# FFN fast gate/up block: direct PSUM half-folding, fourth weight operand's low part by accumulating DMA, spare tile reused for the partial product, DMA latency estimate retuned

A Trainium2 kernel in Tile, reviewed for correctness before it was run.

## The reference

~~~python
import jax
import jax.numpy as jnp
from jax import lax
import numpy as np
D_MODEL = 1024
BATCH = 1
SEQ = 512
DEPTH = 2
CHUNK = 64
HEAD_DIM = 64
N_HEADS_A = 8
N_IDX_HEADS = 8
D_IDX = 64
TOPK_MAX = 256
Q_BLOCK = 128
N_HEADS_B = 8
N_PAST_CHUNKS = 8
BAND = (N_PAST_CHUNKS + 1) * CHUNK
REL_LO = -(CHUNK - 1)
REL_HI = 256
N_REL = REL_HI - REL_LO + 1
ROT_DIM = HEAD_DIM // 4
ROPE_THETA = 500000.0
D_FF = -(-8 * D_MODEL // (3 * 256)) * 256
EPS = 1e-6
W_A = N_HEADS_A * HEAD_DIM
W_B = N_HEADS_B * HEAD_DIM
INDEX_SCALE = (D_IDX ** -0.5) * (N_IDX_HEADS ** -0.5)
IN_SIZES = (W_A, HEAD_DIM, HEAD_DIM, N_IDX_HEADS * D_IDX, D_IDX, N_IDX_HEADS,
            W_B, W_B, W_B, D_MODEL, D_MODEL)
D_IN = sum(IN_SIZES)
kernel_name = 'chunk_causal_hybrid_dsa_band_attention_block'
def rms_norm(x, g):
    xf = x.astype(jnp.float32)
    y = xf * lax.rsqrt(jnp.mean(xf * xf, axis=-1, keepdims=True) + EPS)
    return (y * g.astype(jnp.float32)).astype(x.dtype)
def rope_tables(positions):
    inv_freq = ROPE_THETA ** (-jnp.arange(0, ROT_DIM, 2, dtype=jnp.float32) / ROT_DIM)
    ang = positions.astype(jnp.float32)[..., None] * inv_freq
    return jnp.cos(ang)[:, :, None, :], jnp.sin(ang)[:, :, None, :]
def partial_rope(x, cos, sin):
    half = ROT_DIM // 2
    xr = x[..., :ROT_DIM].astype(jnp.float32)
    x1, x2 = xr[..., :half], xr[..., half:]
    rot = jnp.concatenate([x1 * cos - x2 * sin, x2 * cos + x1 * sin], axis=-1)
    return jnp.concatenate([rot.astype(x.dtype), x[..., ROT_DIM:]], axis=-1)
def to_blocks(a, size):
    b, s = a.shape[:2]
    return a.reshape(b, s // size, size, *a.shape[2:]).swapaxes(0, 1)
def from_blocks(a):
    n, b, size = a.shape[:3]
    return a.swapaxes(0, 1).reshape(b, n * size, *a.shape[3:])
def split_cols(z):
    offs, acc = [], 0
    for w in IN_SIZES[:-1]:
        acc += w
        offs.append(acc)
    return jnp.split(z, offs, axis=-1)
def sparse_indexed_attention(q, k, v, q_idx, k_idx, w_idx):
    s_len = q.shape[1]
    top_k = min(TOPK_MAX, s_len // 4)
    key_pos = jnp.arange(s_len)
    def block(args):
        qb, qib, wb, bid = args
        t = bid * Q_BLOCK + jnp.arange(Q_BLOCK)
        limit = (t // CHUNK + 1) * CHUNK
        admissible = key_pos[None, :] < limit[:, None]
        logits = jnp.einsum('bqhd,bsd->bqhs', qib, k_idx).astype(jnp.float32)
        score = jnp.einsum('bqh,bqhs->bqs', wb.astype(jnp.float32), jax.nn.relu(logits)) * INDEX_SCALE
        score = jnp.where(admissible[None], score, -jnp.inf)
        _, sel = lax.top_k(score, top_k)
        valid = sel < limit[None, :, None]
        kg = jax.vmap(lambda kb, ib: kb[ib])(k, sel)
        vg = jax.vmap(lambda vb, ib: vb[ib])(v, sel)
        s = jnp.einsum('bqhd,bqkd->bqhk', qb, kg).astype(jnp.float32) * (HEAD_DIM ** -0.5)
        s = jnp.where(valid[:, :, None, :], s, -jnp.inf)
        p = jax.nn.softmax(s, axis=-1).astype(vg.dtype)
        return jnp.einsum('bqhk,bqkd->bqhd', p, vg)
    n_blk = s_len // Q_BLOCK
    out = lax.map(block, (to_blocks(q, Q_BLOCK), to_blocks(q_idx, Q_BLOCK),
                          to_blocks(w_idx, Q_BLOCK), jnp.arange(n_blk)))
    return from_blocks(out)
def chunked_band_attention(q, k, v, rel_bias):
    s_len = q.shape[1]
    pad = N_PAST_CHUNKS * CHUNK
    kp = jnp.pad(k, ((0, 0), (pad, 0), (0, 0), (0, 0)))
    vp = jnp.pad(v, ((0, 0), (pad, 0), (0, 0), (0, 0)))
    i = jnp.arange(CHUNK)[:, None]
    j = jnp.arange(BAND)
    rel = jnp.clip(i - j[None, :] + pad, REL_LO, REL_HI) - REL_LO
    bias = rel_bias[:, rel].astype(jnp.float32)
    def chunk(args):
        qc, c = args
        kb = lax.dynamic_slice_in_dim(kp, c * CHUNK, BAND, axis=1)
        vb = lax.dynamic_slice_in_dim(vp, c * CHUNK, BAND, axis=1)
        valid = j >= (N_PAST_CHUNKS - c) * CHUNK
        s = jnp.einsum('bqhd,bkhd->bhqk', qc, kb).astype(jnp.float32) * (HEAD_DIM ** -0.5) + bias[None]
        s = jnp.where(valid[None, None, None, :], s, -jnp.inf)
        p = jax.nn.softmax(s, axis=-1).astype(vb.dtype)
        return jnp.einsum('bhqk,bkhd->bqhd', p, vb)
    out = lax.map(chunk, (to_blocks(q, CHUNK), jnp.arange(s_len // CHUNK)))
    return from_blocks(out)
def setup_inputs(seed: int = 0) -> dict:
    key = jax.random.key(seed)
    ks = jax.random.split(key, 20)
    f32 = jnp.float32
    D = D_MODEL
    nrm = lambda k, shape, scale: jax.random.normal(k, shape, f32) * scale
    x = nrm(ks[0], (BATCH, SEQ, D), 1.0)
    c = nrm(ks[1], (BATCH, D), 1.0)
    offset = jax.random.randint(ks[2], (BATCH, 1), 0, 4096, dtype=jnp.int32)
    positions = (offset + jnp.arange(SEQ, dtype=jnp.int32)[None, :]).astype(jnp.int32)
    return {
        'x': x,
        'c': c,
        'positions': positions,
        'w_ada': nrm(ks[3], (DEPTH, D, 6 * D), 0.5 * D ** -0.5),
        'b_ada': nrm(ks[4], (DEPTH, 6 * D), 0.02),
        'g_mix': 1.0 + nrm(ks[5], (DEPTH, D), 0.02),
        'w_in': nrm(ks[6], (DEPTH, D, D_IN), D ** -0.5),
        'b_in': nrm(ks[7], (DEPTH, D_IN), 0.02),
        'qn_a': 1.0 + nrm(ks[8], (DEPTH, HEAD_DIM), 0.02),
        'kn_a': 1.0 + nrm(ks[9], (DEPTH, HEAD_DIM), 0.02),
        'qn_b': 1.0 + nrm(ks[10], (DEPTH, HEAD_DIM), 0.02),
        'kn_b': 1.0 + nrm(ks[11], (DEPTH, HEAD_DIM), 0.02),
        'rel_bias': nrm(ks[12], (DEPTH, N_HEADS_B, N_REL), 0.1),
        'w_oa': nrm(ks[13], (DEPTH, W_A, D), W_A ** -0.5),
        'w_ob': nrm(ks[14], (DEPTH, W_B, D), W_B ** -0.5),
        'w_out': nrm(ks[15], (DEPTH, D, D), D ** -0.5),
        'g_ffn': 1.0 + nrm(ks[16], (DEPTH, D), 0.02),
        'w_gu': nrm(ks[17], (DEPTH, D, 2 * D_FF), D ** -0.5),
        'w_down': nrm(ks[18], (DEPTH, D_FF, D), D_FF ** -0.5),
    }
def reference(x, c, positions, w_ada, b_ada, g_mix, w_in, b_in, qn_a, kn_a, qn_b, kn_b,
              rel_bias, w_oa, w_ob, w_out, g_ffn, w_gu, w_down):
    b, s_len, _ = x.shape
    cos, sin = rope_tables(positions)
    c_act = jax.nn.silu(c)
    for l in range(DEPTH):
        mod = c_act @ w_ada[l] + b_ada[l]
        sh_m, sc_m, gt_m, sh_f, sc_f, gt_f = jnp.split(mod, 6, axis=-1)
        h = rms_norm(x, g_mix[l]) * (1.0 + sc_m[:, None]) + sh_m[:, None]
        z = h @ w_in[l] + b_in[l]
        qa, ka, va, qi, ki, wi, qb, kb, vb, ga, gb = split_cols(z)
        qa = partial_rope(rms_norm(qa.reshape(b, s_len, N_HEADS_A, HEAD_DIM), qn_a[l]), cos, sin)
        ka = partial_rope(rms_norm(ka.reshape(b, s_len, 1, HEAD_DIM), kn_a[l]), cos, sin)[:, :, 0]
        qi = partial_rope(qi.reshape(b, s_len, N_IDX_HEADS, D_IDX), cos, sin)
        ki = partial_rope(ki.reshape(b, s_len, 1, D_IDX), cos, sin)[:, :, 0]
        y_a = sparse_indexed_attention(qa, ka, va, qi, ki, wi).reshape(b, s_len, W_A) @ w_oa[l]
        qb = rms_norm(qb.reshape(b, s_len, N_HEADS_B, HEAD_DIM), qn_b[l])
        kb = rms_norm(kb.reshape(b, s_len, N_HEADS_B, HEAD_DIM), kn_b[l])
        vb = vb.reshape(b, s_len, N_HEADS_B, HEAD_DIM)
        y_b = chunked_band_attention(qb, kb, vb, rel_bias[l]).reshape(b, s_len, W_B) @ w_ob[l]
        merged = jax.nn.sigmoid(ga) * y_a + jax.nn.sigmoid(gb) * y_b
        x = x + gt_m[:, None] * (merged @ w_out[l])
        h2 = rms_norm(x, g_ffn[l]) * (1.0 + sc_f[:, None]) + sh_f[:, None]
        gate, up = jnp.split(h2 @ w_gu[l], 2, axis=-1)
        x = x + gt_f[:, None] * ((jax.nn.silu(gate) * up) @ w_down[l])
    return x
_drawn_inputs = setup_inputs
def setup_inputs(seed=0):
    import zlib
    import numpy as np
    out = dict(_drawn_inputs(seed))
    spreads = {}
    factors = {'g_mix': 8.0,
     'b_in': 6.628,
     'qn_a': 8.0,
     'kn_a': 8.0,
     'qn_b': 8.0,
     'kn_b': 8.0,
     'rel_bias': 8.0,
     'g_ffn': 6.64}
    for name, (base, spread) in spreads.items():
        noise = np.random.default_rng([zlib.crc32(name.encode()), seed]).standard_normal(out[name].shape)
        drawn = base * np.exp(spread * noise) if base else spread * noise
        out[name] = jnp.asarray(drawn.astype(out[name].dtype))
    for name, factor in factors.items():
        out[name] = (out[name] * factor).astype(out[name].dtype)
    return out
~~~

## The kernel before

This version passed the check below.

Parts that the change does not touch are left out, as marked.

~~~python
import bisect
import heapq
from contextlib import ExitStack
import numpy as np
import concourse.bass as bass
import concourse.tile as tile
from concourse import mybir
from concourse._compat import with_exitstack
F32 = mybir.dt.float32
F32R = mybir.dt.float32r
I32 = mybir.dt.int32
AF = mybir.ActivationFunctionType
OP = mybir.AluOpType
AX = mybir.AxisListType
D = 1024
L = 512
DEPTH = 2
KC = D // 128
TB = L // 128
FF = 2816
FC = FF // 128
H = 8
HD = 64
EPS = 1e-6
NEG = -1e30
TOPK = 128
RSQRT_SEED = float(0x5F3759DF)
INDEX_SCALE = (64 ** -0.5) * (8 ** -0.5)
INV_FREQ = [1.0, 0.1939227432012558, 0.03760603070259094, 0.007292664609849453, 0.0014142135623842478,
            0.00027424818836152554, 5.3182957344688475e-05, 1.0313385246263351e-05]
INV_2PI = 0.15915494309189535
MAGIC = 12582912.0
PI_A = 6.28125
PI_B = 0.00193500518798828125
PI_C = 3.0199160665e-07
PI_MAX = 3.1415925
ADA_ORDER = ("sh_m", "sc_m", "gt_m", "sh_f", "sc_f", "gt_f")
TUNE = {
# ... lines 39 to 64 left out
GEOM = {}
# ... lines 66 to 131 left out
class StandIn(View):
# ... lines 133 to 145 left out
    def get(self):
        if self.made is None:
            self.made = self.pool.tile(*self.args, **self.kw)
# ... lines 149 to 152 left out
class Program:
# ... lines 154 to 177 left out
    def add(self, eng, method, args, kw):
# ... lines 179 to 195 left out
        if method == "dma_start":
            w = (writes + reads)[0]
            n.nbytes = 4 * w.v.size
            if w.tile.tag == "wa":
                n.kind = "ada" if self.kept else "sum"
            elif w.tile.tag in ("relw", "kA", "bias"):
                n.kind = "table"
            elif "accum_op" in kw and w.tile.tag not in ("wl", "wr"):
                n.kind = "sum_on"
            elif reads:
                n.kind = "copy"
# ... lines 207 to 231 left out
    def order(self):
# ... lines 233 to 249 left out
        for n in nodes:
            if n.eng == "SP":
                if n.kind == "copy":
                    continue
                if len(loads) >= EARLY:
                    n.after.add(loads[-EARLY])
                if n.kind not in ("ada", "sum"):
                    loads.append(n.i)
        ends = {}
# ... lines 259 to 290 left out
        while len(out) < len(nodes):
# ... lines 292 to 298 left out
            for e in self.eng:
# ... lines 300 to 333 left out
                if n.nbytes:
# ... lines 335 to 337 left out
                    else:
                        dma = max(dma, t + 1.7) + n.nbytes / 340e3
                        n.done = dma + (LATE.get(n.kind, 2.3) if e == "POOL" else LATE.get(n.kind, 0.6))
                else:
                    n.done = t + extra + n.lat
                free[e] = t + extra + n.busy
                heapq.heappush(events, free[e])
                if e == "POOL" and n.port:
                    port = max(port, free[e])
                out.append(i)
                for b in ends.get(i, ()):
                    b.left -= 1
                    b.freed = max(b.freed, n.done)
                    if not b.left:
                        spaces[b.key].append((b.freed + HOP, b.at))
                        heapq.heappush(events, b.freed + HOP)
                for s, data in n.succ:
                    m = nodes[s]
                    if not data:
                        r = free[e] if m.eng == e else t
                    elif m.eng == e:
                        r = free[e] if e == "PE" else n.done
                    else:
                        r = n.done + HOP + (MARGIN if m.eng == "PE" else 0.0)
                    m.ready = max(m.ready, r)
                    m.left -= 1
                    if not m.left:
                        heapq.heappush(coming, (m.ready, s))
        return out
    def issue(self):
        def real(a):
            return a.real() if isinstance(a, View) else a
        for i in self.order():
            n = self.nodes[i]
            e = self.eng[n.eng]
            for method, args, kw in n.calls:
                getattr(e, method)(*[real(a) for a in args], **{k: real(a) for k, a in kw.items()})
HOP, MARGIN, COLD, EARLIEST = 0.06, 0.25, 6.5, 20.0
AHEAD = {}
LATE = {"ada": 1.3, "sum": 3.0, "table": 2.0, "sum_on": 4.0}
EARLY = 5
def cost(eng, method, writes, reads, args, kw):
    n = max(a.free() for a in writes + reads)
    if method == "dma_start":
        return (0.5 if eng == "SP" else 1.2), 2.2, False
    if eng == "PE":
        cols = args[0].free()
        if method == "transpose":
            return 0.108, 0.26, False
        if kw.get("tile_position") is not None:
            return 0.1068, 0.34, False
        passes = 2 if args[1].tile.args[1] == F32 else 1
        b = passes * max(0.1107, cols / 2400 + 0.0134)
        return b, b + 0.165, False
    on_psum = any(a.tile.psum for a in reads)
    half = 0.11 if on_psum and writes and writes[0].v.shape[0] == 64 else 0.0
    if eng == "ACT":
        b = (0.072 if on_psum else 0.095) + 0.845e-3 * n + half
        for k in ("bias", "scale"):
            if isinstance(kw.get(k), View):
                b += 0.09
                break
        if "accum_out" in kw:
            return b + 0.093, b + 0.28, False
        return b, b + 0.095, False
    if eng == "POOL":
        if n <= TB:
            return 0.33 + 0.18 * n, 0.4 + 0.18 * n, False
        return 0.3 + 2.05e-3 * n, 0.35 + 2.05e-3 * n, True
    two = method in ("tensor_tensor", "scalar_tensor_tensor")
    if method == "reciprocal":
        b = 0.14
    elif method in ("tensor_scalar", "tensor_copy", "memset"):
        b = 0.13 + 0.512e-3 * n if not on_psum else 0.06 + 1.045e-3 * n
    else:
        b = (0.06 if n > 64 else 0.1) + 1.045e-3 * n + half
    if method == "scalar_tensor_tensor" and any(a.v.shape[-1] == 1 and a.free() == 1 for a in reads) and n > 1:
        b += 0.06
    if method == "match_replace":
# ... lines 417 to 447 left out
def trunk(ctx, tc, xT_d, c_d, pos_d, wada_d, cols_d, wmisc_d, wy_d, bmisc_d, by_d, wg_d, qk16_d, relb_d, wo_d, wout_d,
          wgu_d, wdn_d, out_d):
    nc = tc.nc
    prog = Program(nc)
    V, S, G, T, Q = (prog.engine(e) for e in ("DVE", "ACT", "POOL", "PE", "SP"))
    const = ctx.enter_context(tc.tile_pool(name="const", bufs=1))
    wts = ctx.enter_context(tc.tile_pool(name="wts", bufs=3))
    work = ctx.enter_context(tc.tile_pool(name="work", bufs=2))
    small = ctx.enter_context(tc.tile_pool(name="small", bufs=4))
    psum = ctx.enter_context(tc.tile_pool(name="psum", bufs=1, space=bass.MemoryType.PSUM))
    const, wts, work, small = (prog.pool(p) for p in (const, wts, work, small))
    psum = prog.pool(psum, True)
    ctx.enter_context(tc.manual_schedule(engines={mybir.EngineType.PE, mybir.EngineType.DVE, mybir.EngineType.Activation,
                                                  mybir.EngineType.Pool, mybir.EngineType.SP}))
    WB = {"wr": TUNE["wr"], "wh": TUNE["wh"], "wl": TUNE["wl"]}
    UB = {"qA": 8, "kA": 2, "kB": 8, "qB": 4, "vb": 4, "sx": TUNE["sx"], "pt": 8, "wk": 3, "yo": 8}
    PB = {"pj": 4, "s": 2, "t": 1, "y": 1}
    spares = []
    def unit(tag, dt=F32):
        if tag == "kB":
            if not spares:
                both = work.tile([128, 2, 512], F32R, name="u_kB", tag=tag, bufs=UB[tag] // 2)
                spares.append(both[:, 1, :])
                return both[:, 0, :]
            return spares.pop()
        return work.tile([128, 512], dt, name="u_" + tag, tag=tag, bufs=UB[tag])
    def unit4(dt=F32):
        return work.tile([128, TB, 512], dt, name="u_z", tag="z", bufs=1)
    def ps(tag):
        return psum.tile([128, 512], F32, name="p_" + tag, tag=tag, bufs=PB[tag])
# ... lines 478 to 482 left out
    def sm(tag, w, bufs=4):
        return small.tile([128, w], F32, name="s_" + tag, tag=tag, bufs=bufs)
    HALF = (slice(0, 256), slice(256, 512))
    FULL = slice(0, L)
    dummy = const.tile([1, 1], F32, name="dummy")
    V.memset(dummy, 0.0)
    S.activation(dummy, dummy, AF.Silu)
    ones = const.tile([128, 128], F32, name="ones")
    V.memset(ones, 1.0)
    nhalf = const.tile([128, TB], F32, name="nhalf")
    V.memset(nhalf, -0.5)
    mask0 = const.tile([128, 128], F32, name="mask0")
    V.memset(mask0, 0.0)
    V.memset(mask0[0:64, 64:128], NEG)
    idn = const.tile([128, 128], F32, name="idn")
    G.memset(idn, 1.0)
    G.affine_select(idn, idn, pattern=[[1, 128]], compare_op=OP.is_equal, fill=0.0, base=0, channel_multiplier=-1)
    xT = const.tile([128, KC, L], F32, name="xT")
    acc = const.tile([128, L], F32, name="acc")
    cb = const.tile([128, D], F32, name="cb")
    pos = const.tile([128, TB], I32, name="pos")
    colt = const.tile([128, DEPTH, 84], F32, name="colt")
    qk16t = const.tile([128, DEPTH, 4, 16], F32, name="qk16t")
    ccol = const.tile([128, KC], F32, name="ccol")
    prog.in_order("SP")
    LANDS = ((0, 2), (2, 4), (4, 6), (6, 7), (7, 8))
    zw = unit4()
    fast0 = {8: wts.tile([128, 1024], F32, name="w_ada", tag="wa", bufs=2),
             0: wts.tile([128, 1024], F32, name="w_ada", tag="wa", bufs=2)}
# ... lines 512 to 524 left out
    for i in range(2):
        p = ps("pj")
        for j in range(4):
            T.matmul(p[:, j * 128:(j + 1) * 128], ccol[:, 4 * i + j:4 * i + j + 1].to_broadcast([128, 128]), idn,
                     start=j == 0, stop=j == 3, skip_group_check=True)
        S.activation(cb[:, i * 512:(i + 1) * 512], p, AF.Silu)
    S.activation(ccol, ccol, AF.Silu)
    def sumsq(k, c=slice(0, L)):
        if k == 0:
            S.activation(acc[:, c], xT[:, k, c], AF.Square)
        else:
            sq = unit("sx")
            S.activation(sq[:, c], xT[:, k, c], AF.Square)
            V.tensor_tensor(acc[:, c], acc[:, c], sq[:, c], op=OP.add)
    sums = [ps("s"), ps("s")]
    def to_sums(a, c, first, last):
        for i, h in enumerate(HALF):
            if c.start <= h.start < c.stop:
                for t in range(2):
                    T.matmul(sums[i][:, t * 128:(t + 1) * 128], a[:, h.start + t * 128:h.start + (t + 1) * 128], ones,
                             start=first and t == 0, stop=last, skip_group_check=True)
    for k in range(KC - 2):
        sumsq(k)
        if k % 2 == 0:
            keep_warm((4, 3, 2)[k // 2], xT[:, k, :])
    for k in range(KC - 2, KC):
        sq = unit("sx")
        for c in (FULL,) if k < KC - 1 else HALF:
            S.activation(sq[:, c], xT[:, k, c], AF.Square)
            to_sums(sq, c, k < KC - 1, k == KC - 1)
        if k < KC - 1:
            to_sums(acc, FULL, False, False)
    keep_warm(4, acc)
    C16 = const.tile([128, TB, 2, 8], F32, name="C16")
    S16 = const.tile([128, TB, 2, 8], F32, name="S16")
# ... lines 560 to 586 left out
    mod = {l: const.tile([128, 48], F32, name=f"mod{l}") for l in range(DEPTH)}
    def ada(l, blocks, ws=None):
        for i, b in enumerate(blocks):
            if ws is None:
                w = wts.tile([128, 1024], F32, name="w_ada", tag="wa", bufs=2)
# ... lines 592 to 606 left out
    def flush_ada(l, last):
        while any(x == (l, last) for x in pending):
            a, b = pending.pop(0)
            ada(a, [b])
    def tick():
        pace[1] = pace[1] + pace[0] if pending else 0.0
        while pending and pace[1] >= 1.0:
            pace[1] -= 1.0
            a, b = pending.pop(0)
            ada(a, [b])
    def weights(src, n, pool=None):
        tick()
        if apart[0]:
            apart[1] += 1
            own = apart[1] % 4 < 3
            hi = wts.tile([128, 1024], F32R, name="w_hi", tag="wh" if own else "wr", bufs=3)
            lo = wts.tile([128, 1024], F32R, name="w_lo", tag="wl" if own else "wr", bufs=3)
            G.dma_start(hi[:, :n], src)
            S.activation(lo[:, :n], hi[:, :n].bitcast(F32), AF.Copy, scale=-1.0)
            G.dma_start(lo[:, :n], src, accum_op=OP.add)
            return hi, lo
        raw = wts.tile([128, 1024], F32, name="w_raw", tag="wr", bufs=WB["wr"])
        Q.dma_start(raw[:, :n], src)
        hi = wts.tile([128, 1024], F32R, name="w_hi", tag="wh", bufs=WB["wh"])
        S.activation(hi[:, :n], raw[:, :n], AF.Copy)
        lo = wts.tile([128, 1024], F32R, name="w_lo", tag="wl", bufs=WB["wl"])
        if pool is None:
# ... lines 634 to 644 left out
    def norm_tiles():
        pairs = [work.tile([128, 2, 512], F32R, name="h_hl", tag="hh", bufs=KC) for k in range(KC)]
# ... lines 647 to 651 left out
    def norm_scale(rb, c):
# ... lines 653 to 664 left out
        yield 1.0
    def norm_apply(l, g, shn, rb, hs, ks, c, ts=None, tag="sx"):
        for k in ks:
            hi, lo = hs[k][0][:, c], hs[k][1][:, c]
# ... lines 669 to 706 left out
    def weights_in(src, n, homes):
        raw = wts.tile([128, 1024], F32, name="w_raw", tag="wr", bufs=WB["wr"])
        Q.dma_start(raw[:, :n], src)
        parts = []
        for o, tag in zip(range(0, n, 512), homes):
            c = slice(0, min(512, n - o))
            hi, lo = (work.tile([128, 512], F32R, name=t, tag=t, bufs=2) if t == "relw" else unit(t, F32R) for t in tag)
# ... lines 714 to 717 left out
    def bias(src, off, n):
        b = work.tile([128, 512], F32, name="bias", tag="bias", bufs=1)[:, 0:n]
# ... lines 720 to 769 left out
    def qk(q, k, qb, tag=None):
# ... lines 771 to 775 left out
        return p, n
    def attend(l, pairs, qs, ks, vs, add, scale, tag, out, lag, k0=None, both=False):
        items = [(pr, qb, j) for pr in range(len(pairs)) for qb in range(TB) for j in range(2)]
        sm_out, pts, late, more = {}, {}, [], []
# ... lines 780 to 845 left out
    def ada_load(k):
        for b in (8 + k, k):
# ... lines 848 to 853 left out
            if i < 2:
                blk[b] = wts.tile([128, 1024], F32, name="w_ada", tag="wa", bufs=2)
# ... lines 856 to 870 left out
    def raw_load(src, n):
        raw = wts.tile([128, 1024], F32, name="w_raw", tag="wr", bufs=WB["wr"])
        Q.dma_start(raw[:, :n], src)
        return raw
    def split(raw, n, tag=None, part=1024):
        if tag is None:
            hi = wts.tile([128, 1024], F32R, name="w_hi", tag="wh", bufs=WB["wh"])[:, :n]
            lo = wts.tile([128, 1024], F32R, name="w_lo", tag="wl", bufs=WB["wl"])[:, :n]
# ... lines 879 to 892 left out
    def half_scale(p):
# ... lines 894 to 899 left out
        return p[:, 0:256]
    def h_part(k, c, t, scale):
        hi, lo = hs[k]
        V.scalar_tensor_tensor(t[:, c], xT[:, k, c], g0[:, k:k + 1], scale, op0=OP.mult, op1=OP.mult)
# ... lines 904 to 1001 left out
    for l in range(DEPTH):
# ... lines 1003 to 1008 left out
        for i in range(2):
            cg = small.tile([128, TB, 16], F32, name=f"cg{i}", tag=f"cg{i}", bufs=1)
            sg = small.tile([128, TB, 16], F32, name=f"sg{i}", tag=f"sg{i}", bufs=1)
# ... lines 1012 to 1032 left out
        zm = small.tile([128, TB, 200], F32, name="zm", tag="zm", bufs=1)
# ... lines 1034 to 1042 left out
        wis = small.tile([128, TB, 8], F32, name="wis", tag="wis", bufs=1)
# ... lines 1044 to 1057 left out
        def indexer():
# ... lines 1059 to 1062 left out
            for qb in range(1, TB):
                wk[qb] = unit("wk")
                for h in range(H):
                    p, n = qk(qi[h], ki[0], qb, "ty"[h // 2 % 2] if h % 2 else "s")
                    r = unit("sx")
                    S.activation(r[:, :n], p[:, :n], AF.Relu)
                    if h == 0:
# ... lines 1070 to 1104 left out
        def rel(h):
            w = (unit("kA") if h // 2 % 2 else
                 work.tile([128, 512], F32, name="relw", tag="relw", bufs=TUNE["relw"]))
# ... lines 1108 to 1110 left out
        def branch_b(half):
# ... lines 1112 to 1115 left out
            def key(h):
                d = unit("sx").rearrange("p (t j d) -> p t j d", t=TB, j=2)
                V.tensor_tensor(d, z4[:, :, h:h + 1, :].to_broadcast([128, TB, 2, 64]),
                                r[:, :, h:h + 1, None].to_broadcast([128, TB, 2, 64]), op=OP.mult)
# ... lines 1120 to 1136 left out
        def qa_group():
# ... lines 1138 to 1143 left out
            rn = small.tile([128, TB, H], F32, name="rqn", tag="rqn", bufs=1)
# ... lines 1145 to 1148 left out
        def stacks_a():
            dup(0)
            yield from k_dup(dups(0), "kA", ka, 0, TUNE["st_a"][l], colA)
            k0.append(work.tile([128, 512], F32R, name="relw", tag="relw", bufs=TUNE["relw"])[:, 0:256])
# ... lines 1153 to 1157 left out
        def branch_a():
            yield from attend(l, [(2 * i, 2 * i + 1) for i in range(4)], qs, {h: ka[0] for h in range(H)},
                              lambda h, c: zm[:, c, 128:192],
                              lambda h, qb: mask0 if qb == 0 else wk[qb][:, :128 * (qb + 1)],
                              lambda h, qb: qa["r"][:, qb, h:h + 1], "yo", ya, TUNE["lag_a"][l], lambda h: k0[0], l in (1,) and "z")
        mB, ta = [], [acc] if l == 0 else []
        def out_b():
            spare[0] = True
            for n in range(8):
# ... lines 1167 to 1170 left out
                m = unit("qB" if n < 4 else "vb")
                S.activation(m, p, AF.Copy)
                mB.append(m)
        def gate(which, ns):
            spare[0] = True
            for n in ns:
# ... lines 1177 to 1179 left out
                yield from x_block(weights(wg_d[l, 8 * which + n], 1024), hs, p)
                tg = unit("sx" if which else "qA")
                S.activation(tg, p, AF.Tanh, bias=bgh[:, 8 * which + n:8 * which + n + 1], scale=0.5)
                if which:
                    V.scalar_tensor_tensor(mB[n], tg, 1.0, mB[n], op0=OP.add, op1=OP.mult)
# ... lines 1185 to 1206 left out
        for n in range(8):
# ... lines 1208 to 1214 left out
            hi, lo = (mu[j] if mu[j] is not None else unit("kB" if j < 8 else "qB", F32R) for j in (2 * n, 2 * n + 1))
            S.activation(hi, m, AF.Copy, scale=0.5)
            V.scalar_tensor_tensor(lo, m, 0.5, hi.bitcast(F32), op0=OP.mult, op1=OP.subtract)
            mg.append((hi, lo))
# ... lines 1219 to 1222 left out
        for n in range(0, 5):
            p = ps("pj")
            run(x_block(weights(wout_d[l, n], 1024), mg, p))
            residual(p, n, FULL, "gt_m")
            sumsq(n)
        ws = {5: weights(wout_d[l, 5], 1024, 0)}
# ... lines 1229 to 1240 left out
        def norm_half(g, shn, c, ks=range(KC)):
            yield from norm_scale(rb, c)
            norm_apply(l, g, shn, rb, hs, ks, c, hx)
        S.activation(dummy, mg[7][0][0:1, 0:1].bitcast(F32), AF.Silu, scale=0.0)
        hx = [unit("qA") for _ in range(KC)]
        run(out_half(HALF[0]))
# ... lines 1247 to 1257 left out
        def gate_up(fs, c):
            n = c.stop - c.start
            hc = [(a[:, c], b[:, c]) for a, b in hs]
            for f in fs:
                if f not in wgu:
                    wgu[f] = weights(wgu_d[l, f], 1024)
                p = ps("s" if f >= FC else "pj")[:, 0:n]
                yield from x_block(wgu[f], hc, p, 0.65 * n / 512)
                if f < FC:
                    sg = unit("sx")[:, 0:n]
                    S.activation(sg, p, AF.Silu)
                    sgs[f, c.start] = sg
                    a_tiles(f)
                else:
                    f -= FC
                    sg, (hi, lo) = sgs[f, c.start], aa[f]
                    V.tensor_tensor(sg, sg, p, op=OP.mult)
                    S.activation(hi[:, c], sg, AF.Copy)
                    V.tensor_tensor(lo[:, c], sg, hi[:, c].bitcast(F32), op=OP.subtract)
        b11, b21, b22 = ([h.tile[:, :, c] for h, _ in hs[k:k + 4]] for k, c in ((0, HALF[0]), (4, HALF[0]), (4, HALF[1])))
        t1, t2, t3, t4 = [], [], [], []
        def fast_operands():
            dsh = sm("dsh", 4, 1)
            V.tensor_tensor(dsh, modcol(l, "sh_f", 4, 4), modcol(l, "sh_f", 0, 4), op=OP.subtract)
            tags = ["pt"] * 7 + ["yo"] * 8 + ["kA"]
            for k in range(4):
# ... lines 1284 to 1289 left out
                V.scalar_tensor_tensor(b[:, HALF[0]], b[:, HALF[1]], sh, b[:, HALF[0]], op0=OP.subtract, op1=OP.subtract)
                for x, (u, v) in ((a, (t1, t3)), (b, (t4, t2))):
                    both = [unit(tags.pop(0), F32R) for _ in range(2)]
                    for w, c in zip(both, HALF):
                        S.activation(w[:, HALF[0]], x[:, c], AF.Copy)
                    for w, c in zip(both, HALF):
                        S.activation(w[:, HALF[1]], w[:, HALF[0]].bitcast(F32), AF.Copy, scale=-1.0)
                        G.dma_start(w[:, HALF[1]], x[:, c], accum_op=OP.add)
                    for w, y in zip(both, (u, v)):
                        y.append(w.rearrange("p (s c) -> p s c", s=2))
        zt = unit4()
        def split(hi, lo, x):
            S.activation(hi, x, AF.Copy)
            V.tensor_tensor(lo, x, hi.bitcast(F32), op=OP.subtract)
        def operand():
            return (wts.tile([128, 1024], F32R, name="w_hi", tag="wh", bufs=WB["wh"]),
                    wts.tile([128, 1024], F32R, name="w_lo", tag="wl", bufs=WB["wl"]))
        def gate_up_fast(f):
            tick()
            A, B = slice(0, 512), slice(512, 1024)
            wg = wts.tile([128, 1024], F32, name="w_raw", tag="wr", bufs=WB["wr"])
            wu = zt[:, 2 * (f % 2):2 * (f % 2) + 2, :].rearrange("p a b -> p (a b)")
            Q.dma_start(wu, wgu_d[l, FC + f])
            Q.dma_start(wg, wgu_d[l, f])
            G.dma_start(wu[:, A], wgu_d[l, FC + f][:, B], accum_op=OP.add)
            w0 = operand()
            split(w0[0][:, A], w0[1][:, A], wg[:, A])
            split(w0[0][:, B], w0[1][:, B], wg[:, B])
            V.tensor_tensor(wg[:, A], wu[:, A], wg[:, A], op=OP.add)
            w1 = operand()
            S.activation(w1[0][:, A], wg[:, A], AF.Copy, scale=-1.0)
            V.scalar_tensor_tensor(w1[1][:, A], wg[:, A], -1.0, w1[0][:, A].bitcast(F32), op0=OP.mult, op1=OP.subtract)
            split(w1[0][:, B], w1[1][:, B], wu[:, A])
            V.tensor_tensor(wg[:, B], wg[:, B], wg[:, A], op=OP.add)
            s3 = work.tile([128, 512], F32, name="bias", tag="bias", bufs=1)
            V.tensor_tensor(s3, wg[:, A], wu[:, B], op=OP.subtract)
            w2 = operand()
            split(w2[0][:, A], w2[1][:, A], s3)
            split(w2[0][:, B], w2[1][:, B], wg[:, B])
            w3 = tuple(work.tile([128, 512], F32R, name=t, tag=t, bufs=2) if t == "relw" else unit(t, F32R)
                       for t in (("relw", "relw") if f % 2 else ("kA", "pt")))
            split(*w3, wu[:, B])
            def product(p, w, o, x, start, both=True):
                n = 4 if f >= FS else 1
                for i in range(0, 4, n):
                    with prog.atom():
                        for j in range(i, i + n):
                            hi = w[0][:, o + j * 128:o + (j + 1) * 128]
                            if both:
                                T.matmul(p, hi, x[j], start=start and j == 0, stop=False, skip_group_check=True)
                            else:
                                T.matmul(p[:, HALF[0]], hi, x[j][:, 0, :], start=start and j == 0, stop=False, skip_group_check=True)
                                T.matmul(p[:, HALF[0]], hi, x[j][:, 1, :], start=False, stop=False, skip_group_check=True)
                        for j in range(i, i + n):
                            lo = w[1][:, o + j * 128:o + (j + 1) * 128]
                            T.matmul(p[:, HALF[0]], lo, x[j][:, 0, :], start=False, stop=j == 3, skip_group_check=True)
            def folded(out, x):
                V.tensor_tensor(out, x[:, HALF[0]], x[:, HALF[1]], op=OP.add)
            px, py, pv = (ps(t) for t in (("pj", "pj", "pj") if f % 2 else ("s", "s", "t")))
            g, u, v = unit("sx"), unit("sx"), unit("sx")
            wy, wv = FULL, HALF[0]
            product(px, w0, 0, b11, True)
            S.activation(g, px, AF.Copy)
            product(py, w0, 512, b21, True, True)
            V.tensor_tensor(g[:, wy], g[:, wy], py[:, wy], op=OP.add)
            folded(g[:, HALF[0]], g)
            S.activation(g[:, HALF[0]], g[:, HALF[0]], AF.Silu)
            product(px, w1, 0, t2, False)
            S.activation(acc, px, AF.Copy)
            product(pv, w1, 512, t1, True, False)
            S.activation(v[:, wv], pv[:, wv], AF.Copy)
            product(px, w2, 0, t3, False)
            S.activation(u, px, AF.Copy)
            product(pv, w2, 512, b22, False, False)
            V.tensor_tensor(u[:, wv], u[:, wv], v[:, wv], op=OP.add)
            folded(u[:, HALF[1]], u)
            V.tensor_tensor(acc[:, wv], acc[:, wv], pv[:, wv], op=OP.add)
            folded(g[:, HALF[1]], acc)
            S.activation(g[:, HALF[1]], g[:, HALF[1]], AF.Silu)
            product(px, w3, 0, t4, False)
            S.activation(u[:, HALF[0]], px[:, HALF[1]], AF.Copy)
            V.tensor_tensor(u[:, HALF[0]], u[:, HALF[0]], px[:, HALF[0]], op=OP.add)
            V.scalar_tensor_tensor(u, u, -1.0, g, op0=OP.mult, op1=OP.mult)
            hi, lo = a_tiles(f)
            S.activation(hi, u, AF.Copy)
            if f in (FS - 1, FC - 1):
                V.tensor_tensor(lo, u, hi.bitcast(F32), op=OP.subtract)
            else:
                S.activation(lo, hi.bitcast(F32), AF.Copy, scale=-1.0)
                G.dma_start(lo, u, accum_op=OP.add)
        def fast_blocks(fs):
            for f in fs:
                gate_up_fast(f)
        wgu, sgs = {}, {}
        wgu[FC + 1] = weights_in(wgu_d[l, FC + 1], 1024, (("vb", "vb"), ("vb", "vb")))
        weave(gate_up((0, FC, 1, FC + 1), HALF[0]), norm_half(g, "sh_f", HALF[1]), 1.0, TUNE["n2"])
        run(gate_up((0, FC, 1, FC + 1), HALF[1]))
        fast_operands()
        run(gate_up((2, FC + 2), FULL))
        FS = 8
        def down(n, c, ws, f0, f1, home=None):
            p = ps("pj")[:, 0:c.stop - c.start]
            m = 8 if f0 == 0 else 7
            for i, c0 in enumerate(range(f0, f1, m)):
                if i * m == len(ws):
                    src = wdn_d[l, n, :, c0 * 128:(c0 + m) * 128]
                    if home is None:
                        hi, lo = weights(src, m * 128)
                        ws += [(hi[:, o:o + 128], lo[:, o:o + 128]) for o in range(0, m * 128, 128)]
                    else:
                        ws += weights_in(src, m * 128, (home, home))
                for j in range(m):
                    mm3(p, ws[i * m + j],
                        (aa[c0 + j][0][:, c], aa[c0 + j][1][:, c]), c0 + j == f0, c0 + j == f1 - 1)
                    yield 0.65 * (c.stop - c.start) / 512
            residual(p, n, c, "gt_f")
            if f1 == FC:
                if l == DEPTH - 1:
                    Q.dma_start(out_d[:, n, c], xT[:, n, c])
                else:
                    sumsq(n, c)
        KH = (FC - FS) // 2
        d1, d2, d3, d4 = [], [], [], []
        def down_operands():
            homes = ["hh"] * 8 + ["pt"] * 4 + ["kA"] + ["yo"]
            def home():
                t = homes.pop(0)
                if t == "hh":
                    p = work.tile([128, 2, 512], F32R, name="h_hl", tag="hh", bufs=KC)
                    return p[:, 0, :], p[:, 1, :]
                return unit(t, F32R), unit(t, F32R)
            for k in range(KH):
                if k % 2 and l == DEPTH - 1:
                    w = wts.tile([128, 1024], F32, name="w_ada", tag="wa", bufs=2)
                    a, b = w[:, 0:512], w[:, 512:1024]
                elif k % 2:
                    a, b = unit("sx"), unit("sx")
                else:
                    a, b = zt[:, k % 4, :], zt[:, k % 4 + 1, :]
# ... lines 1429 to 1434 left out
                for x, (u, v) in ((a, (d1, d3)), (b, (d4, d2))):
                    hi, lo = home()
                    if l == DEPTH - 1 and k in (0,1):
                        S.activation(hi, x, AF.Copy)
                        S.activation(lo, hi.bitcast(F32), AF.Copy, scale=-1.0)
                        G.dma_start(lo, x, accum_op=OP.add)
                    else:
                        split(hi, lo, x)
                    u.append((hi[:, HALF[0]], lo[:, HALF[0]]))
                    v.append((hi[:, HALF[1]], lo[:, HALF[1]]))
        def down_fast(n):
            w = KH * 128
            ga, gb = (wts.tile([128, 1024], F32, name="w_raw", tag="wr", bufs=WB["wr"])[:, 0:w] for _ in range(2))
# ... lines 1448 to 1451 left out
            def parts(x, cut=0):
                hi, lo = (t[:, 0:w] for t in operand())
                for o in range(0, w, cut or w):
                    split(hi[:, o:min(w, o + (cut or w))], lo[:, o:min(w, o + (cut or w))], x[:, o:min(w, o + (cut or w))])
                return [(hi[:, j:j + 128], lo[:, j:j + 128]) for j in range(0, w, 128)]
            def pieces(x):
                ws = []
                for i in range(2):
                    n = min(512, w - 512 * i)
                    hi, lo = (unit("yo", F32R)[:, 0:n] for _ in range(2))
                    split(hi, lo, x[i][:, 0:n])
                    ws += [(hi[:, j:j + 128], lo[:, j:j + 128]) for j in range(0, n, 128)]
                return ws
            def product(p, ws, x, start=True):
                for j in range(KH):
                    mm3(p, ws[j], x[j], start and j == 0, j == KH - 1, skip_group_check=True)
            lower = [[(h[:, HALF[i]], o[:, HALF[i]]) for h, o in aa[f:f + KH]] for f, i in
                     ((FS, 0), (FS + KH, 0), (FS + KH, 1))]
            b11, b21, b22 = lower
            ra, rb, rc, rd, re = (ps(t)[:, 0:256] for t in ("s", "s", "t", "y", "pj"))
            g, c, o = unit("sx"), unit("sx")[:, HALF[0]], None
            w11 = parts(ga)
            V.tensor_tensor(s3[0], ga[:, 0:512], ua[:, 0:512], op=OP.subtract)
# ... lines 1475 to 1479 left out
            u1 = g[:, HALF[0]]
            product(ra, w11, b11)
            S.activation(u1, ra, AF.Copy)
            if True:
                residual(u1, n, HALF[0], "gt_f")
                rf = ps("pj")[:, 0:256]
                product(rf, w12, b21)
                residual(rf, n, HALF[0], "gt_f")
            else:
                product(ra, w12, b21, False)
                residual(ra, n, HALF[0], "gt_f")
            product(re, parts(gb, 512 if l == DEPTH - 1 and n == 2 else 0), b22)
            V.tensor_tensor(c, u1, re, op=OP.add)
            product(rb, parts(ga), d2)
            V.tensor_tensor(c, c, rb, op=OP.add)
            V.tensor_tensor(u1, u1, rb, op=OP.add)
            product(rc, pieces(s3), d3)
            V.tensor_tensor(g[:, HALF[1]], u1, rc, op=OP.add)
            product(rd, parts(ua), d1)
            V.tensor_tensor(c, c, rd, op=OP.add)
            residual(c, n, HALF[1], "gt_f")
            V.tensor_tensor(g[:, HALF[1]], g[:, HALF[1]], rd, op=OP.add)
            w22 = parts(ub)
            if l == DEPTH - 1 and n == 6:
# ... lines 1504 to 1506 left out
                Q.dma_start(out_d[:, 7, HALF[1]], xT[:, 7, HALF[1]])
                product(rc, w22, d4, False)
                residual(rc, 7, HALF[0], "gt_f")
                Q.dma_start(out_d[:, 7, HALF[0]], xT[:, 7, HALF[0]])
                return
            product(rc, w22, d4, False)
            V.tensor_tensor(u1, u1, rc, op=OP.add)
            residual(g, n + 1, FULL, "gt_f")
            for i in (n, n + 1):
                if l == DEPTH - 1:
# ... lines 1517 to 1523 left out
        for n in range(8):
            run(down(n, FULL, [], 0, FS))
        pace[0] = 0.6
        fast_blocks(range(FS, FC))
        pairs = ((4,), (2, 4, 6))[l]
        down_operands()
        for n in range(pairs[0]):
            run(down(n, FULL, [], FS, FC))
        for n in pairs:
            down_fast(n)
        for n in range(pairs[-1] + 2, 7 if l + 1 == DEPTH else 6):
            run(down(n, FULL, [], FS, FC))
        if l + 1 < DEPTH:
            flush_ada(l + 1, 23)
# ... lines 1538 to 1541 left out
        if l + 1 < DEPTH:
            run(down(6, HALF[0], w6, FS, FC, ("yo", "yo")))
        if l + 1 == DEPTH:
            if pairs[-1] < 6:
                run(down(7, HALF[0], ws, FS, FC))
                run(down(7, HALF[1], ws, FS, FC))
            break
        run(down(7, HALF[0], ws, FS, FC))
        hs, l0 = hs_next, l
        def norm_next(c):
            yield from norm_scale(rb, c)
            norm_apply(l0 + 1, g, "sh_m", rb, hs, range(KC), c, None, "pt")
        weave(chain(down(6, HALF[1], w6, FS, FC), down(7, HALF[1], ws, FS, FC)), norm_next(HALF[0]), 1.0, TUNE["n3"])
        pp = [ps("pj") for _ in range(TB)]
        wq, wz = {}, {}
# ... lines 1557 to 1566 left out
def layout(x, c, positions, w_ada, b_ada, g_mix, w_in, b_in, qn_a, kn_a, qn_b, kn_b, rel_bias, w_oa, w_ob, w_out,
# ... lines 1568 to 1578 left out
    groups = [np.arange(qi, qi + 512), np.r_[kb:kb + 256, qb:qb + 256], np.r_[kb + 256:kb + 512, qb + 256:qb + 512],
              np.arange(vb, vb + 512), np.arange(qa, qa + 512)]
    a["wy"] = np.stack([w_in[:, :, g].reshape(DEPTH, 4, 2, 128, 512).transpose(0, 1, 3, 2, 4).reshape(DEPTH, 4, 128, 1024)
                        for g in groups], axis=1)
    few = w_in[:, :, qi:qi + 480].reshape(DEPTH, 4, 2, 128, 480).transpose(0, 1, 3, 2, 4).reshape(DEPTH, 4, 128, 960)
    a["wy"][:, 0, :, :, 0:960] = few
    a["by"] = np.stack([b_in[:, g] for g in groups], axis=1)
    def xblk(w):
# ... lines 1587 to 1604 left out
_ORDER = ["xT", "c", "pos", "wada", "cols", "wmisc", "wy", "bmisc", "by", "wg", "qk16", "relb", "wo", "wout", "wgu",
          "wdn"]
def kernel(**inputs):
# ... lines 1608 to 1611 left out
    args = [nc.dram_tensor(f"in_{k}", arrays[k].shape, mybir.dt.from_np(arrays[k].dtype), kind="ExternalInput").ap()
            for k in _ORDER]
    out = nc.dram_tensor("out_xT", (128, KC, L), F32, kind="ExternalOutput").ap()
# ... lines 1615 to 1620 left out
~~~

## The change

The fast gate/up block moves work off the vector engine and shortens the matmul sequence. All products now use one form: a 512-column pass of the high weight over both input parts, then a 256-column pass of the low weight. The two PSUM halves are folded afterwards. The low part of `w3` is built as the negated high part plus an accumulating DMA from DRAM, and the copy of `pv` lives in the idle `zm` slot instead of a third `sx` unit. The scheduler's latency estimate for `sum_on` transfers drops from 4.0 to 2.0.

~~~diff
--- before.py
+++ after.py
@@ -373,9 +373,9 @@
             for method, args, kw in n.calls:
                 getattr(e, method)(*[real(a) for a in args], **{k: real(a) for k, a in kw.items()})
 HOP, MARGIN, COLD, EARLIEST = 0.06, 0.25, 6.5, 20.0
 AHEAD = {}
-LATE = {"ada": 1.3, "sum": 3.0, "table": 2.0, "sum_on": 4.0}
+LATE = {"ada": 1.3, "sum": 3.0, "table": 2.0, "sum_on": 2.0}
 EARLY = 5
 def cost(eng, method, writes, reads, args, kw):
     n = max(a.free() for a in writes + reads)
     if method == "dma_start":
@@ -1327,44 +1327,43 @@
             split(w2[0][:, A], w2[1][:, A], s3)
             split(w2[0][:, B], w2[1][:, B], wg[:, B])
             w3 = tuple(work.tile([128, 512], F32R, name=t, tag=t, bufs=2) if t == "relw" else unit(t, F32R)
                        for t in (("relw", "relw") if f % 2 else ("kA", "pt")))
-            split(*w3, wu[:, B])
-            def product(p, w, o, x, start, both=True):
+            S.activation(w3[0], wu[:, B], AF.Copy)
+            S.activation(w3[1], w3[0].bitcast(F32), AF.Copy, scale=-1.0)
+            G.dma_start(w3[1], wgu_d[l, FC + f][:, B], accum_op=OP.add)
+            def product(p, w, o, x, start):
                 n = 4 if f >= FS else 1
                 for i in range(0, 4, n):
                     with prog.atom():
                         for j in range(i, i + n):
                             hi = w[0][:, o + j * 128:o + (j + 1) * 128]
-                            if both:
-                                T.matmul(p, hi, x[j], start=start and j == 0, stop=False, skip_group_check=True)
-                            else:
-                                T.matmul(p[:, HALF[0]], hi, x[j][:, 0, :], start=start and j == 0, stop=False, skip_group_check=True)
-                                T.matmul(p[:, HALF[0]], hi, x[j][:, 1, :], start=False, stop=False, skip_group_check=True)
+                            T.matmul(p, hi, x[j], start=start and j == 0, stop=False, skip_group_check=True)
                         for j in range(i, i + n):
                             lo = w[1][:, o + j * 128:o + (j + 1) * 128]
                             T.matmul(p[:, HALF[0]], lo, x[j][:, 0, :], start=False, stop=j == 3, skip_group_check=True)
             def folded(out, x):
                 V.tensor_tensor(out, x[:, HALF[0]], x[:, HALF[1]], op=OP.add)
             px, py, pv = (ps(t) for t in (("pj", "pj", "pj") if f % 2 else ("s", "s", "t")))
-            g, u, v = unit("sx"), unit("sx"), unit("sx")
-            wy, wv = FULL, HALF[0]
+            g, u = unit("sx"), unit("sx")
+            v = small.tile([128, TB, 200], F32, name="zm", tag="zm", bufs=1).rearrange("p t c -> p (t c)")[:, 0:512]
             product(px, w0, 0, b11, True)
-            S.activation(g, px, AF.Copy)
-            product(py, w0, 512, b21, True, True)
-            V.tensor_tensor(g[:, wy], g[:, wy], py[:, wy], op=OP.add)
-            folded(g[:, HALF[0]], g)
+            S.activation(g[:, HALF[0]], px[:, HALF[1]], AF.Copy)
+            V.tensor_tensor(g[:, HALF[0]], g[:, HALF[0]], px[:, HALF[0]], op=OP.add)
+            product(py, w0, 512, b21, True)
+            V.tensor_tensor(g[:, HALF[0]], g[:, HALF[0]], py[:, HALF[0]], op=OP.add)
+            V.tensor_tensor(g[:, HALF[0]], g[:, HALF[0]], py[:, HALF[1]], op=OP.add)
             S.activation(g[:, HALF[0]], g[:, HALF[0]], AF.Silu)
             product(px, w1, 0, t2, False)
             S.activation(acc, px, AF.Copy)
-            product(pv, w1, 512, t1, True, False)
-            S.activation(v[:, wv], pv[:, wv], AF.Copy)
+            product(pv, w1, 512, t1, True)
+            S.activation(v, pv, AF.Copy)
             product(px, w2, 0, t3, False)
             S.activation(u, px, AF.Copy)
-            product(pv, w2, 512, b22, False, False)
-            V.tensor_tensor(u[:, wv], u[:, wv], v[:, wv], op=OP.add)
+            product(pv, w2, 512, b22, False)
+            V.tensor_tensor(u, u, v, op=OP.add)
             folded(u[:, HALF[1]], u)
-            V.tensor_tensor(acc[:, wv], acc[:, wv], pv[:, wv], op=OP.add)
+            V.tensor_tensor(acc, acc, pv, op=OP.add)
             folded(g[:, HALF[1]], acc)
             S.activation(g[:, HALF[1]], g[:, HALF[1]], AF.Silu)
             product(px, w3, 0, t4, False)
             S.activation(u[:, HALF[0]], px[:, HALF[1]], AF.Copy)
~~~

## The check

The check is the build for the chip, then a run in the instruction-level simulator with its race detector on. The run must end, and the outputs must be finite and agree with the reference within bounds. The ways it can end:

A. it passes
B. a data race: two accesses to the same memory (SBUF, PSUM or DRAM) that nothing orders, a PSUM bank conflict among them
C. a semaphore race: a wait that different increments can meet, or an increment or clear that is not ordered with a wait and can change what the wait sees
D. deadlock or hang: instructions wait on each other for ever, whether the build finds the cycle, the simulator stops, or the run times out
E. NaN or inf turns up in an output or on the way
F. wrong values: finite, but they differ from the reference by more than the check allows
G. a read of memory that was never written or still holds another tile's data, or an access out of bounds
H. the build refuses the kernel: no space, an operand or instruction that the hardware rules do not allow, or a check of the builder such as low-precision accumulation
I. the chip stops the program with an error

## The review, before the run

**`zm` slot reused as `v` (least trust).** The attention's `zm` has `bufs=1`. Its value reads, `zm[:, c, 128:192]`, come earlier in the code than the FFN. `v` is a new tile of the same tag and shape. The flattened view has 4 × 200 = 800 columns, of which 0:512 are used.

`S.activation(v, pv, AF.Copy)` writes all 512 columns. The only reader is `V.tensor_tensor(u, u, v, op=OP.add)`.

One slot serves every trip, so trip f+1's copy waits for trip f's add. That add needs `u_f`, `px_f` and `v_f`, and nothing from f+1. If f+1 took the slot first there would be a cycle through `acc` and `pv`. First writes of one tag follow code order, and `w1_f` is built before `w1_{f+1}`. The scheduler returns a space only when `b.left` reaches zero. Layer 1's `zm` is first written after the last `v` has been read. `sx` demand falls from three tiles to two, and no new SBUF is claimed.

**`w3` low part.** `wu[:, B]` still holds the raw DRAM half, because the accumulating DMA touches only `wu[:, A]`. So `w3[0]` is the rounded B and `w3[1]` becomes −hi. Adding `wgu_d[l, FC + f][:, B]` then gives B − hi, the value `split` produced.

The DMA has a DRAM fp32 source, an F32R destination and an add. It is issued from GpSimd, where the Trainium skill's DMA page says casts and accumulates belong. `weights` already uses the same form. The ACT write, the DMA and the low matmuls touch the same tile, so they are ordered by its dependencies. The DRAM side is input only.

On odd trips the destination tag is `relw`, so the scheduler labels the DMA "table" rather than "sum_on". The visible uses of that label are latency estimates and SP load limits, and this DMA is on POOL.

**PSUM coverage.** Each product's first matmul writes `p` over 512 columns with `start` at j == 0, so both halves of `pv` are written before `v` reads them. Later products use `start=False` and add to both halves. The low matmuls reach only columns 0:256. The upper half never gets `stop=True`, but `px` and `py` had that form in the passing version.

**PSUM readers.**
- ACT reads `px[:, HALF[1]]` into `g[:, HALF[0]]`, and the DVE add reads that same `g` half and `px[:, HALF[0]]`. The dependency on `g` keeps the two engines off the bank together.
- The next product on `px` waits for that DVE read.
- `pv` is copied by ACT, accumulated by PE, then read by DVE. Each step conflicts with the one before, so Tile orders them.
- No DVE instruction in the block has two PSUM inputs: the pairs are `g`/`px`, `g`/`py`, `acc`/`pv` and `u`/`px`.

**Algebra.**
- `g` low half = px[H1] + px[H0] + py[H0] + py[H1], the former folded sum.
- `u` = px + v over 512 columns, then folded. This equals the old value, since v[H0] + v[H1] is what the half-width `pv` held.
- `acc` += pv over 512 columns, then folded into `g[:, HALF[1]]`. The same argument applies.
- `g[:, HALF[1]]` is no longer written early. Its first access is the output of `folded`, which reads only `acc`.

Only the fp32 summation order changes, so the error stays at the previous scale.

**`LATE`.** It feeds only `n.done` estimates. The emitted order remains topological and slot releases are still counted, so a wrong estimate costs time. Tile generates the waits.

**Other.** No caller still passes `both`, and every visible `product` call inside the block has five arguments. `down_fast` defines its own `product`. Direct `.rearrange` and `.bitcast` on tiles are used elsewhere. Slices are 512 wide on both sides of the new DMA.

Chances: A 90%, B 2%, C 0.5%, D 3%, E 0.5%, F 1.5%, G 1%, H 1.5%, I 0%.

Forecast: A.

## The result

The version passed the check. It also gave the right result on a Trainium2 chip.

## Which parts matter

Each of these was run through the same check:

- the change without its part at lines 1331 to 1332 (from `split(*w3, wu[:, B])`) of the kernel before: passed the check

## Why

The passing check and the right chip result settle the outcome. One further run decides a single part: with `split(*w3, wu[:, B])` and its neighbouring line restored, the version also passes. So the rest of the change does not lean on the new way of building `w3`, and both ways pass. No other part was taken out alone (not run). The reasons below come from reading the code.

**The `zm` slot.** `v` now takes tag `zm` with `bufs=1`. In code order the holder is `v` of trip f and the waiter is `v` of trip f+1, which needs the slot at `S.activation(v, pv, AF.Copy)`. The holder's only reader is `V.tensor_tensor(u, u, v, op=OP.add)`, in the same trip, and it needs nothing from trip f+1. The slot therefore comes free. Copy and add both cover 512 columns of the 800, so no unwritten column is read.

A slip here would be to read `v` after an operation that depends on the next trip's `v`. The slot would then never come free (not run).

**Widths of `pv`.** The old `product(..., False)` added both input parts into columns 0:256. The new form writes 512 columns with `T.matmul(p, hi, x[j], ...)`, and the first product on `pv` passes `start` as `True`. Columns 0:256 hold high weight times high input plus low weight times high input. Columns 256:512 hold high weight times low input.

All readers were widened together: the copy, `V.tensor_tensor(u, u, v, op=OP.add)` and `V.tensor_tensor(acc, acc, pv, op=OP.add)`, each add followed by `folded`. Widening the copy but keeping the narrow product would read columns that this `pv` never wrote. Widening the product but keeping a narrow add would drop the high-weight, low-input term (not run).

**The `g` sum.** It was one full-width sum and a fold. It is now `px[:, HALF[1]]`, `px[:, HALF[0]]`, `py[:, HALF[0]]` and `py[:, HALF[1]]` added in turn: the same four terms. The next product on `px` uses `start=False`, so it must follow the DVE read of `px`; the dependency on that tile orders them. `g[:, HALF[1]]` loses its early write, but `folded(g[:, HALF[1]], acc)` fills it before `Silu` and before the final product read it.

**The low part of `w3`.** Within a trip, `wu[:, B]` is written only by its load; the accumulating DMA goes to `wu[:, A]`. DRAM therefore still holds the value that was rounded into `w3[0]`, and −hi plus that value is the low part. The same trick on `wu[:, A]` with a single DRAM source would be wrong, because that half already holds a sum (not run). The transfer comes from `G`, in the same form that `weights` uses.

**`LATE`.** Even trips put `w3[1]` in `pt`, labelled "sum_on"; odd trips put it in `relw`, labelled "table". Both estimates are now 2.0. In the printed lines the value enters the estimated `n.done`, which steers the issue order and the time at which a space counts as free; it removes no data dependency.

The evidence does not settle speed, nor the dependency and slot code of `Program` in the lines left out.

## On a chip

A simulator pass leaves open real DMA timing. The Trainium skill's DMA page says that an accumulating DMA reads its destination and writes it later with nothing holding the bytes in between, so the `w3[1]` transfer relies on its waits. The chip run gave the right result, which covers the orders that occurred in that run and no others.

## The review in hindsight

The forecast of A was right. The deciding step was to name the only reader of `v` and note that it "needs `u_f`, `px_f` and `v_f`, and nothing from f+1", so that the single `zm` slot is given back from trip to trip. The term-by-term algebra for `g`, `u` and `acc`, and the check that `wu[:, B]` is untouched by the accumulating DMA, closed the value risks. The part-out run agrees that either way of building `w3` is sound.

One supporting clause is weak: "`w1_f` is built before `w1_{f+1}`". The build order of an operand does not by itself fix the order of the two copies into `zm`. The clause before it, that first writes of one tag follow code order, is what carries the point; `Program` reorders the nodes itself, and no printed line of it shows that rule. Also, the statement "Only the fp32 summation order changes", if taken for the whole change, passes over the fact that the low part of `w3` is now cast to F32R on the DMA path instead of by VectorE; the passing runs show that this does no harm within the bounds.

## What to carry to other kernels

When a temporary moves into a one-slot tag borrowed from an earlier phase, name its last reader and check that this reader needs nothing from the next trip. When a partial result in PSUM changes width, check the first writer, every copy, every add and the fold together, and write out which term each half holds. When a low part is rebuilt by adding DRAM data to a negated high part, check that the on-chip source still equals the DRAM data, with no sum made in place before it.
